# A change to a kernel

A Trainium2 kernel in raw Bass. Each change is traced through the code before it is run; then its result is given, and at the end why.

## The inputs

From the reference program:

~~~python
D_MODEL = 2048
BATCH = 1
SEQ = 256
DEPTH = 2
CHUNK = 64
Q_BLOCK = 128
N_A = DEPTH // 2
N_B = DEPTH - N_A
PLE_DIM = 256
RMS_EPS = 1e-6
NEG_INF = -1e30
SB_HEAD_DIM = 128
SB_HEADS = D_MODEL // SB_HEAD_DIM
SB_WIDTH = SB_HEADS * SB_HEAD_DIM
QK_NOPE_DIM = 128
QK_ROPE_DIM = 64
V_HEAD_DIM = 128
MLA_HEADS = D_MODEL // V_HEAD_DIM
Q_LORA_RANK = D_MODEL // 4
KV_LORA_RANK = D_MODEL // 4
MLA_WIDTH = MLA_HEADS * V_HEAD_DIM
QK_HEAD_DIM = QK_NOPE_DIM + QK_ROPE_DIM
ROPE_THETA = 10000.0
DEPTH_2 = 1
MIX_WIDTH = D_MODEL
ATTN_WIDTH = MIX_WIDTH // 2
CONV_WIDTH = MIX_WIDTH - ATTN_WIDTH
N_HEADS = 8
HEAD_DIM = ATTN_WIDTH // N_HEADS
QK_DIM = HEAD_DIM // 2
CONV_K = 3
D_FF = ((8 * D_MODEL + 3 * 256 - 1) // (3 * 256)) * 256
N_BUCKETS = 32
MAX_DISTANCE = 128
NORM_EPS = 1e-6
SUBLN_EPS = 1e-5
IN_COLS = 3 * ATTN_WIDTH + 3 * CONV_WIDTH
_drawn_inputs = setup_inputs
def setup_inputs(seed=0):
    out = dict(first_inputs(seed))
    for name, value in second_inputs(seed + 1).items():
        if name != "x":
            out[name + "_2"] = value
    return out
def setup_inputs(seed=0):
    import zlib
    import numpy as np
    out = dict(_drawn_inputs(seed))
    spreads = {}
    factors = {'lambda_q2_2': 8.0,
     'lambda_k2_2': 8.0,
     'subln_gain_2': 31.068,
     'conv_norm_gain_2': 22.538,
     'norm_ffn_post_2': 2.675,
     'lambda_q1_2': 64.0,
     'lambda_k1_2': 8.0}
    for name, (base, spread) in spreads.items():
        noise = np.random.default_rng([zlib.crc32(name.encode()), seed]).standard_normal(out[name].shape)
        drawn = base * np.exp(spread * noise) if base else spread * noise
        out[name] = __import__('jax').numpy.asarray(drawn.astype(out[name].dtype))
    for name, factor in factors.items():
        out[name] = (out[name] * factor).astype(out[name].dtype)
    return out
~~~

## The kernel

This version passes the check below. Parts that the changes do not touch are left out, as marked.

~~~python
import math
from contextlib import ExitStack
import numpy as np
import concourse.bass as bass
from concourse import mybir
F32 = mybir.dt.float32
F32R = mybir.dt.float32r
BF16 = mybir.dt.bfloat16
ALU = mybir.AluOpType
ACT = mybir.ActivationFunctionType
AX = mybir.AxisListType
P = 128
S = 256
D = 2048
KD = D // P
DFF = 5632
NRAW = 4
NSPL = 4
AHEAD = 4
CH = 1024
CONST = ["ident", "flip", "tri", "ones", "perm", "mask", "cos", "sin", "negA", "negB"]
CW = {"cos": 256, "sin": 256}
class Queue:
    def __init__(self, sem):
        self.sem, self.n, self.ops, self.seen = sem, 0, [], {}
    def wait(self, *tokens):
        for t in tokens:
            if t is None:
                continue
            if isinstance(t, list):
                self.wait(*t)
                continue
            sem, value = t
            if self.seen.get(sem, 0) < value:
                self.seen[sem] = value
                self.ops.append(lambda e, sem=sem, value=value: e.wait_ge(sem, value))
    def do(self, fn, *tokens, inc=True):
        self.wait(*tokens)
# ... lines 39 to 42 left out
        self.ops.append(lambda e: fn(e).then_inc(self.sem, 1))
        return (self.sem, self.n)
    def dma(self, fn, sem, value, *tokens):
        self.wait(*tokens)
        self.ops.append(lambda e: fn(e).then_inc(sem, 16))
# ... lines 48 to 51 left out
def build(nc, a, cst, onehot, out, stop=None):
    ctx = ExitStack()
    with ctx:
        BASE = 16512
        pos = [BASE]
        def at(name, shape, dt, off):
            return nc.alloc_sbuf_tensor_at(name, shape, dt, offset=off)
# ... lines 59 to 63 left out
        xT = sb("xT", [P, KD, S])
        H = sb("H", [P, KD, 2 * S], F32R)
        R1 = pos[0]
        O = at("O", [P, KD, 2 * S], F32R, R1)
        SL = [R1 + 32768 + 18432 * s for s in range(2)]
        qT = [at(f"qT{s}", [P, 4, S], F32, SL[s]) for s in range(2)]
        kT = [at(f"kT{s}", [P, 4, S], F32, SL[s] + 4096) for s in range(2)]
        Vn = [at(f"Vn{s}", [P, 2, 512], F32, SL[s] + 8192) for s in range(2)]
        gT = [at(f"gT{s}", [P, 4, S], F32, SL[s] + 12288) for s in range(2)]
        qR = [at(f"qR{s}", [P, 2, S], F32, SL[s] + 16384) for s in range(2)]
# ... lines 74 to 81 stand in the diff
        XN = at("XN", [P, 2, D], F32, SL[0])
        YN = at("YN", [P, 2, D], F32, R1)
        GN = at("GN", [P, 2, P], F32, SL[1])
        OH = at("OH", [32, 384], F32, SL[1] + 1024)
        RB = at("RB", [32, 8], F32, SL[1] + 2560)
        MR = at("MR", [1, 384], F32, SL[1] + 2592)
        BV = at("BV", [8, 384], F32, SL[1] + 4128)
        LM = at("LM", [1, 4, 64], F32, SL[1] + 5664)
        LP = at("LP", [1, 2, 64], F32, SL[1] + 6688)
        LS = at("LS", [1, 8], F32, SL[1] + 7200)
        NG = at("NG", [P, 2, P], F32, SL[1] + 7232)
        pos[0] = R1 + 69632
# ... lines 94 to 98 left out
        PN = sb("PN", [P, 2, S])
        RAW = sb("RAW", [P, NRAW, CH])
        WH = sb("WH", [P, NSPL, CH], F32R)
        WL = sb("WL", [P, NSPL, CH], F32R)
        C = {n: sb("c_" + n, [P, CW.get(n, P)]) for n in CONST[:8]}
        identb = sb("identb", [P, P], BF16)
        negb = [sb(f"negb{i}", [P, P], BF16) for i in range(2)]
        GAIN = sb("GAIN", [P, 256])
        NLAM = sb("NLAM", [P, 3])
# ... lines 108 to 110 left out
        RSX = sb("RSX", [P, S])
        RS = sb("RS", [P, S])
        RC = sb("RC", [P, 2])
        F1 = sb("F1", [P, 2, 384])
        F2 = sb("F2", [P, 2, 384])
        RV, RW = SQ[:, 0, :], SQ[:, 1, :]
# ... lines 117 to 122 stand in the diff
        bvd = nc.dram_tensor("bvd", (8, 384), F32, kind="Internal").ap()
        def sem(name):
            return ctx.enter_context(nc.semaphore(name))
        s_pe, s_act, s_dve = sem("s_pe"), sem("s_act"), sem("s_dve")
        s_raw = [sem(f"s_raw{i}") for i in range(NRAW)]
        s_in = [sem(f"s_in{i}") for i in range(16)]
        s_out = sem("s_out")
        def program(chunks_known):
            PE, AC, DV, SP, GP = Queue(s_pe), Queue(s_act), Queue(s_dve), Queue(None), Queue(None)
            chunks = []
            def V(fn, *t):
                return DV.do(fn, *t)
# ... lines 135 to 137 left out
            def act(o, i, f, *t, **kw):
                need = 1 if f in (ACT.Exp, ACT.Ln) else 2 if f in (ACT.Silu, ACT.Sigmoid) else table[0]
                if need == 1 and table[0] != 1:
                    AC.do(lambda e: e.preload_act_table_set("natural_log_exp_and_others"), inc=False)
                table[0] = need
                return A(lambda e: e.activation(o, i, f, **kw), *t)
            def tt(o, x, y, op, *t):
                return V(lambda e: e.tensor_tensor(o, x, y, op), *t)
            def ts(o, x, s1, s2, op0, op1, *t):
                if op1 is None:
                    return V(lambda e: e.tensor_scalar(o, x, s1, None, op0), *t)
                return V(lambda e: e.tensor_scalar(o, x, s1, s2, op0, op1), *t)
            def stt(o, x, s, y, op0, op1, *t):
                return V(lambda e: e.scalar_tensor_tensor(out=o, in0=x, scalar=s, in1=y, op0=op0, op1=op1), *t)
            def mm(o, l, r, start=False, *t, inc=False):
                return PE.do(lambda e: e.matmul(o, l, r, start=start, stop=True, skip_group_check=True), *t, inc=inc)
            def tr(o, i, *t, inc=False):
                idn = C["ident"][:, :] if i.shape[0] == P else C["ident"][0:i.shape[0], 0:i.shape[0]]
                return PE.do(lambda e: e.transpose(o, i, idn), *t, inc=inc)
            small = [0]
            def load(dst, src, q=None, *t):
                i = small[0]
                small[0] += 1
                return (q or GP).dma(lambda e: e.dma_start(dst, src), s_in[i], 16, *t)
# ... lines 162 to 165 left out
            def load_chunk():
                i = loaded[0]
                if i >= len(chunks_known):
                    return
                loaded[0] += 1
                slot = i % NRAW
                SP.wait(raw_free.get(i - NRAW))
                for off, n, src in chunks_known[i][0]:
                    dst = RAW[:, slot, off:off + n]
                    raw_count[slot] += 16
                    if len(src.shape) == 3:
                        dst = dst.rearrange("p (a b) -> p a b", a=src.shape[1])
                    raw_tok[i] = SP.dma(lambda e, dst=dst, src=src: e.dma_start(dst, src),
                                        s_raw[slot], raw_count[slot])
            def split_chunk():
# ... lines 181 to 186 left out
                th = act(hi, raw, ACT.Copy, raw_tok[i], spl_free.get(i - NSPL))
# ... lines 188 to 197 left out
            bg = []
            fg = []
            def step(q):
                while q:
                    try:
                        next(q[0])
                        return
                    except StopIteration:
                        q.pop(0)
            def bgstep():
                step(bg)
# ... lines 209 to 219 stand in the diff
            ring = [0]
            def take(n):
                b = ring[0]
                ring[0] = (b + n) % 6
                return b
            def dense(src, c0, nt, kts, xs, xt, per=2, natural=False, view=None):
                nk = len(kts)
                b0 = take(2 if natural else (nt + 1) // 2 * 2)
                w = nt * P
                toks = []
                for ci in range(0, nk, per):
# ... lines 231 to 237 left out
                    if chunks_known:
                        PE.wait(spl_tok[i])
# ... lines 240 to 242 left out
                    if natural:
                        if ci == 0:
                            PE.wait(bank_free[b0], bank_free[b0 + 1])
                        for j, k in enumerate(ks):
                            n = ci + j
                            PE.wait(xt(n))
# ... lines 249 to 257 left out
                    else:
                        for t in range(nt):
                            b = (b0 + t) % 6
                            if ci == 0:
                                PE.wait(bank_free[b])
                            for j, k in enumerate(ks):
                                n = ci + j
                                PE.wait(xt(n))
# ... lines 266 to 277 left out
            def release(b, tok, n=2):
                for i in range(n):
                    bank_free[b + i] = tok
# ... lines 281 to 286 left out
            tmp_free = [None, None]
            tmp_at = [0]
            def tmp():
                i = tmp_at[0]
                tmp_at[0] = 1 - i
                return i, TMP[i]
            def bc(ap, n=2):
                return ap.unsqueeze(1).broadcast_to([P, n, ap.shape[-1]])
            def split_x(src, dst, k0, n, dep, *war):
                th = act(dst[:, k0:k0 + n, 0:S], src, ACT.Copy, dep, *war)
                return tt(dst[:, k0:k0 + n, S:2 * S], src, dst[:, k0:k0 + n, 0:S].bitcast(F32),
                          ALU.subtract, th)
            st = {"first": True, "acc": None, "accfree": None, "sq": None, "rs": None}
            def sq_add(src, dep):
                if st["first"]:
                    st["acc"] = act(ACC[:, :, :], src, ACT.Square, dep, st["accfree"])
                    st["first"] = False
                    return st["acc"]
# ... lines 305 to 310 stand in the diff
                t = mm(ps[:, 6, 0:S], C["ones"][:, :], ACC[:, 1, :], inc=True)
                st["accfree"], st["first"] = t, True
                t = ts(RV, ps[:, 6, 0:S], 1.0 / dim, eps, ALU.mult, ALU.add, t)
                bank_free[6] = t
                st["sq"] = t = rsqrt(rs[:, :], RV, RW, t)
                if cols:
                    yield
                    yield
                    PE.wait(bank_free[7], t)
                    tr(ps[:, 7, 0:P], rs[:, 0:P])
                    t2 = tr(ps[:, 7, P:S], rs[:, P:S], inc=True)
                    t2 = V(lambda e: e.tensor_copy(RC[:, :], ps[:, 7, 0:S:P]), t2)
                    bank_free[7] = t2
                    t = [t, t2]
                done[0] = t
# ... lines 326 to 331 left out
            def rsqrt(o, v, w, dep):
                t = act(w, v, ACT.Ln, dep)
                t = act(o, w, ACT.Exp, t, scale=-0.5)
                t = stt(w, o, -0.5, o, ALU.mult, ALU.mult, t)
                t = tt(w, w, v, ALU.mult, t)
                return stt(o, w, 1.5, o, ALU.add, ALU.mult, t)
            def norm_to(src, g0, dst, n, r, *war):
                toks = {}
                for c in range(0, n, 2):
                    i, tm = tmp()
                    for j in range(2):
                        t = stt(tm[:, j, :], src[:, c + j, :], GAIN[:, g0 + c + j:g0 + c + j + 1], RS[:, :],
                                ALU.mult, ALU.mult, r, tmp_free[i])
                    t = split_x(tm[:, :, :], dst, c, 2, t, *war)
                    tmp_free[i] = t
# ... lines 347 to 358 stand in the diff
            for n in CONST:
                w = CW.get(n, P)
                if n in CONST[:8]:
                    cl.append((C[n][:, :], off, w))
                else:
                    cl.append((NG[:, CONST.index(n) - 8, :], off, w))
# ... lines 365 to 371 stand in the diff
                if gi[0] < P < gi[0] + rows:
                    gi[0] = P
                r = gi[0]
                gcol[name] = r
                gi[0] += rows
                load_rows.append((GN[r % P:r % P + rows, r // P, 0:src.shape[-1]], src))
# ... lines 378 to 380 left out
            t_g0 = load(load_rows[0][0], load_rows[0][1], AC)
# ... lines 382 to 399 left out
            t_p = load(PN[:, :, :], a["p"][0, 0].rearrange("(t p) d -> p t d", p=P))
            i = small[0]
            small[0] += 1
            for n_, (dst, src) in enumerate(load_rows[1:]):
                t_g = GP.dma(lambda e, dst=dst, src=src: e.dma_start(dst, src), s_in[i], 16 * (n_ + 1))
            nrow2 = gi[0] - P
            t_oh = load(OH[:, :], onehot[0:32, :])
            t_mr = load(MR[:, :], onehot[32:33, :])
            t_rb = load(RB[:, :], a["rel_bias_2"])
            i = small[0]
            small[0] += 1
# ... lines 411 to 419 stand in the diff
            bank_free[7] = t_g0
# ... lines 421 to 437 stand in the diff
                for k in range(2):
                    for t in range(2):
                        e_ = tr(ps[:, 7, k * S + t * P:k * S + (t + 1) * P], PN[:, t, k * P:(k + 1) * P],
                                inc=(k == 1 and t == 1))
                i, tm = tmp()
                t = V(lambda e: e.tensor_copy(tm[:, :, :], ps[:, 7, :].rearrange("p (k s) -> p k s", k=2)),
                      e_, tmp_free[i])
                bank_free[7] = t
                t = split_x(tm[:, :, :], CQ, 0, 2, t, *war)
                tmp_free[i] = t
                return [e_, t]
            def setup_late():
                yield from rstd_first()
                PE.wait(bank_free[7], t_g)
# ... lines 452 to 462 left out
                PE.wait(bank_free[6], t_oh, t_rb, t_mr)
# ... lines 464 to 476 left out
                t = V(lambda e: e.reciprocal(LS[:, 5:6], LS[:, 7:8]), t)
                t = tt(LS[:, 4:5], LS[:, 4:5], LS[:, 5:6], ALU.mult, t)
                t = stt(LS[:, 6:7], LS[:, 5:6], 1e-5, LS[:, 5:6], ALU.mult, ALU.mult, t)
                yield
                yield
                PE.wait(bank_free[7], t)
                t = mm(ps[:, 7, 0:3], C["ones"][0:1, :], LS[:, 4:7], True, inc=True)
                t = V(lambda e: e.tensor_copy(NLAM[:, :], ps[:, 7, 0:3]), t)
                bank_free[7] = t
                late["t"] = t
# ... lines 487 to 492 stand in the diff
            OB, o_war = [O], [None]
            o_tok = {}
            slot_pe = [None, None]
            f_free = {"F1": None, "F2": None}
            def pv(slot, vi, nb, w_tok, fin):
                for j in range(nb):
                    PE.wait(w_tok, fin)
                    vc = (vi + j) * P
                    mm(ps[:, 6 + j, 0:S], Vn[slot][:, 0, vc:vc + P], F1[:, j, 0:S], True)
                    t = mm(ps[:, 6 + j, P:S], Vn[slot][:, 1, vc:vc + P], F1[:, j, S:384], inc=(j == nb - 1))
                f_free["F1"] = t
                slot_pe[slot] = t
                return t
# ... lines 506 to 512 left out
            def attn_a(slot, h0, i0, toks):
                PE.wait(bank_free[6], bank_free[7], toks[0:2])
# ... lines 515 to 529 left out
                yield
                PE.wait(t)
                for j in range(2):
                    b = 6 + j
                    mm(ps[:, b, 0:384], C["tri"][:, :], F2[:, j, :])
                    mm(ps[:, b, P:S], C["negones"], F2[:, j, S:384])
                    for c in (0, S):
                        t = mm(ps[:, b, c:c + P], identb[:, :], negb[0][:, :], inc=(j == 1 and c == S))
                f_free["F2"] = t
                yield
# ... lines 540 to 547 stand in the diff
                t = V(lambda e: e.tensor_reduce(SM[:, 2:2 + n], ps[:, b0:b0 + n, P:384], AX.X, ALU.max))
                t = ts(SM[:, 4:8], SM[:, 0:4], -scale, None, ALU.mult, None, t)
                for j in range(n):
                    for q in range(2):
                        c0, c1 = (0, P) if q == 0 else (P, 384)
                        cc = 2 * q + j
                        tn = A(lambda e, j=j, c0=c0, c1=c1, cc=cc: e.activation(
                            F2[:, j, c0:c1], ps[:, b0 + j, c0:c1], ACT.Exp, bias=SM[:, 4 + cc:5 + cc],
                            scale=scale, accum_out=SM[:, 8 + cc:9 + cc]), t, f_free["F2"])
                t = V(lambda e: e.reciprocal(SM[:, 12:16], SM[:, 8:12]), tn)
                return t
            f_free["SM"] = None
            def turn(j, t):
                PE.wait(t)
# ... lines 562 to 564 left out
            def attn_b(slot, h0, i0, toks, kr_tok):
                PE.wait(bank_free[6], bank_free[7], toks[0:4], kr_tok)
# ... lines 567 to 579 left out
                for j in range(2):
                    for q in range(2):
                        c0, c1 = (0, P) if q == 0 else (P, 384)
                        cc = 12 + 2 * q + j
                        t = ts(F2[:, j, c0:c1], F2[:, j, c0:c1], SM[:, cc:cc + 1], None, ALU.mult, None, t)
                yield
                yield
                turn(0, t)
                t = turn(1, t)
                f_free["F2"] = t
# ... lines 590 to 597 stand in the diff
                for j in range(2):
                    b, r0 = 6 + j, 64 * j
                    q, k = qT[slot][r0:r0 + 64, i, :], kT[slot][r0:r0 + 64, i, :]
                    mm(ps[:, b, 0:P], q[:, 0:P], k[:, 0:P], True)
                    mm(ps[:, b, P:384], q[:, P:S], k)
                    mm(ps[:, b, 0:P], C["flip"][:, :], RT[:, h, P:S])
                    t = mm(ps[:, b, P:384], C["flip"][:, :], RT[:, h, :], inc=(j == 1))
                yield
                t = softmax(6, 2, 1.0, t)
                t2 = ts(SM[:, 0:2], SM[:, 13:16:2], NLAM[:, 0:1], None, ALU.mult, None, t)
                t2 = ts(SM[:, 2:4], SM[:, 12:16:2], NLAM[:, 1:2], None, ALU.mult, None, t2)
                for q in range(2):
                    c0, c1 = (0, P) if q == 0 else (P, 384)
                    t = ts(F2[:, 0, c0:c1], F2[:, 0, c0:c1], SM[:, 2 + q:3 + q], None, ALU.mult,
                           None, t2)
                for q in range(2):
                    c0, c1 = (0, P) if q == 0 else (P, 384)
# ... lines 615 to 619 stand in the diff
                yield
                t = act(F1[:, 0, :], ps[:, 6, 0:384], ACT.Copy, t, f_free["F1"])
                yield
                t = pv(slot, i, 1, t, toks)
                yield
                i_, tm = tmp()
                t = V(lambda e: e.tensor_copy(tm[:, 0, :], ps[:, 6, 0:S]), t, tmp_free[i_])
                release(6, t, 1)
                t = tt(tm[:, 1, :], tm[:, 0, :], tm[:, 0, :], ALU.mult, t)
                yield
                t = mm(ps[:, 7, 0:S], C["ones"][:, :], tm[:, 1, :], True, t, inc=True)
                t = ts(F1[:, 0, 0:S], ps[:, 7, 0:S], 1.0 / P, NLAM[:, 2:3], ALU.mult, ALU.add, t)
                release(7, t, 1)
                t = ts(F1[:, 0, 0:S], F1[:, 0, 0:S], 2.0 ** -63, None, ALU.max, None, t)
                t = rsqrt(tm[:, 1, :], F1[:, 0, 0:S], F1[:, 1, 0:S], t)
                s_ = gcol["sub"]
                t = stt(tm[:, 0, :], tm[:, 0, :], GAIN[:, s_:s_ + 1], tm[:, 1, :], ALU.mult, ALU.mult, t)
                th = act(O[:, h, 0:S], tm[:, 0, :], ACT.Copy, t)
                t = tt(O[:, h, S:2 * S], tm[:, 0, :], O[:, h, 0:S].bitcast(F32), ALU.subtract, th)
                tmp_free[i_] = t
                o_tok[h] = t
            def proj(src, c0, xs, xt, dst, nk=KD, scale=1.0, natural=False, free=None, wk=2, view=None, nt=4,
                     r=None, silu=False):
                toks = dense(src, c0, nt, list(range(nk)), xs, xt, natural=natural, view=view, per=wk)
                if natural:
                    b, t = toks[0]
                    if r is None:
                        t = act(dst, ps[:, b:b + 2, :], ACT.Copy, t, free)
                    else:
                        for j in range(2):
                            t = act(dst[:, j, :], ps[:, b + j, :], ACT.Copy, t, need(r, 0), free,
                                    scale=RC[:, j:j + 1])
                    release(b, t)
                    return t
                return finish(toks, dst, scale, free, r, silu)
# ... lines 655 to 672 left out
            def out_proj(src, kts, xs, xt, dst, first=True, last=True, free=None):
                for m in range(4):
# ... lines 675 to 683 left out
                    if last:
                        for n_, t in enumerate(outs):
                            sq_add(dst[:, 4 * m + 2 * n_:4 * m + 2 * n_ + 2, :], t)
            def residual(src, g0, r, toks, after):
                for c in range(0, KD, 2):
                    i, tm = tmp()
                    for j in range(2):
                        t = stt(tm[:, j, :], src[:, c + j, :], GAIN[:, g0 + c + j:g0 + c + j + 1], RS[:, :],
                                ALU.mult, ALU.mult, r, tmp_free[i])
                    t = tt(xT[:, c:c + 2, :], xT[:, c:c + 2, :], tm[:, :, :], ALU.add, t, st.get("xr"))
# ... lines 694 to 703 stand in the diff
                o_dead = (s_pe, PE.n)
                def pp(m):
                    toks = dense(wpp, 512 * m, 4, [0, 1], CQ, lambda n: need(late, "p")[1])
                    pp_tok.extend(finish(toks, PP[:, 4 * m:4 * m + 4, :], free=slot_pe[1]))
                def split_again(c, t):
# ... lines 709 to 718 stand in the diff
                    outs = summed(toks)
                    outs = [(i, tm, act(tm, tm, ACT.Sigmoid, t)) for i, tm, t in outs]
                    cs = [4 * m, 4 * m + 2]
                    outs = [(i, tm, tt(tm, tm, PP[:, c:c + 2, :], ALU.mult, t, pp_tok[c // 2]))
                            for c, (i, tm, t) in zip(cs, outs)]
                    for c, (i, tm, t) in zip(cs, outs):
                        t = tt(xT[:, c:c + 2, :], xT[:, c:c + 2, :], tm, ALU.add, t)
                        tmp_free[i] = t
                        then(c, h_tok, t, o_dead)
                        st["xr"] = sq_add(xT[:, c:c + 2, :], t)
# ... lines 729 to 735 stand in the diff
                if j >= 2:
                    need(o_tok, 4 * (j - 2) + 3)
                fr = [slot_pe[s]]
                if j == 1:
                    need(late, "t")
                    fr = [late["t"], late["bv"]]
# ... lines 742 to 750 stand in the diff
                                    lambda c, toks, t, w_: gained(c, gcol["kv"], H, toks, t, h_free))
# ... lines 752 to 758 stand in the diff
                        yield
                fg.append(make_hb())
                wd = a["w_dkv"]
                def latent(src, c0, xs, xt, gname, dst, cqd):
                    outs = proj(src, c0, xs, xt, RAWL, r=r_b)
                    for n_, t in enumerate(outs):
# ... lines 765 to 775 stand in the diff
                    i, tm = tmp()
                    t = tt(tm[:, 1, :], ps[:, 7, 0:S], C["sin"][:, :], ALU.mult, e_, tmp_free[i])
                    bank_free[7] = t
                    tc_ = tt(tm[:, 0, :], x, C["cos"][:, :], ALU.mult)
                    t = tt(dst, tm[:, 0, :], tm[:, 1, :], ALU.add, t, tc_)
# ... lines 781 to 787 stand in the diff
                    return [(j * P, 64, src), (j * P + 64, 64, src)]
                [(b, t)] = dense(None, 0, 1, list(range(KD)), H, lambda n: t_kv[n], per=8, view=view)
                hkv_dead = (s_pe, PE.n)
                t = sum_pair(KR[:, :].unsqueeze(1), b, t, n=1)
                t = tt(KR[:, :], KR[:, :], RSX[:, :], ALU.mult, t)
                bg.append(rope(KR[:, :], KR[:, :], t, kr))
                need(t_ckv, 3)
                bg.append(latent(a["w_in_b"][0], 0, O, lambda n: need(t_hb, n), "cq", CQ, t_cq))
                w_uq = a["w_uq"][0].rearrange("r (h e) -> r h e", e=192)
                o_tok.clear()
                OB[0], o_war[0] = H, hkv_dead
                for j in range(4):
# ... lines 800 to 802 left out
                    fr = [slot_pe[s]]
                    tk = proj(a["w_uk"], 512 * j, CKV, lambda n: t_ckv[n], kT[s], nk=4, free=fr)
                    tv = proj(a["w_uv"], 512 * j, CKV, lambda n: t_ckv[n], Vn[s][:, :, :], nk=4, natural=True,
                              free=fr)
# ... lines 807 to 809 left out
                    def group_g():
                        return proj(a["w_in_b"][0], 512 + 512 * j, O, lambda n: need(t_hb, n), gT[s],
                                    free=fr, r=r_b, silu=True)
                    if j == 0:
                        tg = group_g()
# ... lines 815 to 818 left out
                    if j > 0:
                        tg = group_g()
# ... lines 821 to 823 left out
                    for i0 in (0, 2):
                        def both(i0=i0, s=s, j=j, toks=[tk, tq, tr_, tv, tg], qq=qr):
                            yield from attn_b(s, 4 * j + i0, i0, toks, [kr[0], qq[0][0], qq[1][0]])
                        bg.append(both())
                cq_dead = (s_pe, PE.n)
                late.pop("p")
                def p_again():
                    late["p"] = p_split(t_p1, cq_dead)
                    yield
                bg.append(p_again())
                t_h2, dead = mixer_tail(1, a["w_out_b"][0], a["w_ple_proj"][1], a["w_ple_gate"][1],
# ... lines 835 to 841 stand in the diff
                for h in range(8):
                    src = bass.AP(bvd.tensor, h * 384, [[1, P], [1, S]])
                    rt_tok = GP.dma(lambda e, h=h, src=src: e.dma_start(RT[:, h, :], src), s_in[i], 16 * (h + 1))
                th2 = lambda n: t_h2[n]
                w = a["w_in_2"][0]
                o_tok.clear()
                OB[0], o_war[0] = O, dead
                for j in range(2):
                    fr = [slot_pe[j], st["xr"]]
                    tq = proj(w, 512 * j, H, th2, qT[j], scale=0.125, free=fr, r=r_c)
                    tk = proj(w, 1024 + 512 * j, H, th2, kT[j], free=fr, r=r_c)
                    tv = proj(w, 2048 + 512 * j, H, th2, Vn[j][:, :, :], natural=True, free=fr, r=r_c)
# ... lines 854 to 861 stand in the diff
                        g = GC[:, 2 * n_:2 * n_ + 2, :]
# ... lines 863 to 889 stand in the diff
                        o_tok[8 + c] = o_tok[9 + c] = t
                        yield
                bg.append(conv_norm())
                out_proj(a["w_out_2"][0], list(range(KD)), O, lambda n: need(o_tok, n), T)
                r = rstd_now(D, 1e-6)
                t_h3, r_d = {}, {}
                def h3(c, t):
# ... lines 897 to 903 stand in the diff
                wg, wu, wdn = a["w_gate_2"][0], a["w_up_2"][0], a["w_down_2"][0]
                acts_free = (s_pe, PE.n)
                for part, (f0, f1) in enumerate(((0, 6), (6, 11))):
                    a_tok = {}
                    for f in range(f0, f1):
                        toks = dense(wg, 512 * f, 4, list(range(KD)), H, th3)
                        need(t_h3, KD - 1)
                        sg = finish(toks, SG, r=r_d, silu=True)
                        toks = dense(wu, 512 * f, 4, list(range(KD)), H, th3)
                        for n_, (i, tm, t) in enumerate(summed(toks, r_d)):
# ... lines 914 to 936 left out
            for m in range(4):
                next(fin)
                next(fin)
                for t in range(2):
                    b = take(2)
                    PE.wait(bank_free[b], x_done[4 * m + 2])
                    for j in range(4):
                        e_ = tr(ps[:, b, j * P:(j + 1) * P], xT[:, 4 * m + j, t * P:(t + 1) * P], inc=(j == 3))
# ... lines 945 to 950 left out
            SP.wait(late["bv"], (s_out, nout))
            return chunks, PE, AC, DV, SP, GP
        chunks, *_ = program([])
        _, PE, AC, DV, SP, GP = program(chunks)
# ... lines 955 to 957 left out
        def _(e):
# ... lines 959 to 961 left out
        def _(e):
# ... lines 963 to 965 left out
        def _(e):
            AC.play(e)
        @block.gpsimd
        def _(e):
            GP.play(e)
        @block.sync
        def _(e):
# ... lines 973 to 1025 left out
~~~

## The check

Each version is built for the chip and then run in the instruction-level simulator with its race detector on. The run must end, and the outputs must be finite and agree with the reference within bounds. A version can fail by a data race, a semaphore race, a deadlock, NaN or inf, wrong values, a read of memory that it has not written, or a refusal by the build. The simulator fills memory that was never written with NaN and refuses most reads of bytes that still belong to an earlier tile. The race detector takes semaphore waits and drains, with what follows from them, as order. Queue order serves between TensorE's matmuls and transposes, except in the row-tile case below; on another engine it does not order a compute instruction's write after an earlier compute instruction's read, whatever the distance. It also counts as data races, when nothing orders them, two engines on one PSUM bank and 32-partition quadrant, reads included; two matmuls from different row tiles of one tiling mode into one bank and quadrant; and two Pool instructions in which different Q7 cores both read or both write the same 16 partitions, the cores being counted from each operand's start partition. A wait on an engine's compute instruction covers its earlier compute instructions. Most reads of SBUF or PSUM bytes last written under another tensor's name are refused, padding included.

## Change 1, to the kernel above

~~~diff
--- before.py
+++ after.py
@@ -74,8 +74,8 @@
         T = at("T", [P, KD, S], F32, SL[0])
         PP = at("PP", [P, KD, S], F32, SL[1])
         RAWL = at("RAWL", [P, 4, S], F32, SL[1])
-        GC = at("GC", [P, 4, S], F32, SL[0])
-        CT = at("CT", [P, 8, S], F32, SL[0] + 4096)
+        GC = at("GC", [P, 4, S], F32, SL[0] + 12288)
+        CT = [at(f"CT{m}", [P, 4, S], F32, SL[1 - m] + 12288 * (1 - m)) for m in range(2)]
         ACTS = at("ACTS", [P, 24, 2 * S], F32R, R1)
         T2 = at("T2", [P, KD, S], F32, R1 + 49152)
         SG = at("SG", [P, 4, S], F32, R1 + 65536)
@@ -117,6 +117,7 @@
         SM = sb("SM", [P, 16])
         NONES = sb("NONES", [P, P])
         C["negones"] = NONES[:, :]
+        print('free', 229344 - pos[0])
         if pos[0] > 229344:
             raise ValueError(f"SBUF over by {pos[0] - 229344}")
         ps = ctx.enter_context(nc.psum_tensor("ps", [P, 8, 512], F32))
@@ -209,11 +210,14 @@
             def drain():
                 while bg:
                     step(bg)
+            def at_once(q, gen, n=0):
+                for _ in range(n):
+                    next(gen)
+                q.append(gen)
             def need(d, n):
                 while n not in d:
-                    if fg:
-                        step(fg)
-                    else:
+                    step(fg)
+                    if n not in d:
                         step(bg)
                 return d[n]
             bank_free = {b: None for b in range(8)}
@@ -305,6 +309,10 @@
                 t = act(SQ[:, :, :], src, ACT.Square, dep, st["sq"])
                 st["acc"] = st["sq"] = tt(ACC[:, :, :], ACC[:, :, :], SQ[:, :, :], ALU.add, t, st["acc"])
                 return t
+            def later(n, gen):
+                for _ in range(n):
+                    yield
+                yield from gen
             def rstd(dim, eps, rs, done, cols=False):
                 PE.wait(bank_free[6], st["acc"])
                 mm(ps[:, 6, 0:S], C["ones"][:, :], ACC[:, 0, :], True)
@@ -347,12 +355,13 @@
                     toks[c] = toks[c + 1] = t
                 return toks
             def gained(c, g0, dst, toks, dep, *war):
-                i, tm = tmp()
                 for j in range(2):
-                    t = ts(tm[:, j, :], xT[:, c + j, :], GAIN[:, g0 + c + j:g0 + c + j + 1], None, ALU.mult, None,
-                           dep, tmp_free[i])
-                t = split_x(tm[:, :, :], dst, c, 2, t, *war)
-                tmp_free[i] = t
+                    g = GAIN[:, g0 + c + j:g0 + c + j + 1]
+                    th = act(dst[:, c + j, 0:S], xT[:, c + j, :], ACT.Copy, dep, *war, scale=g)
+                for j in range(2):
+                    g = GAIN[:, g0 + c + j:g0 + c + j + 1]
+                    t = stt(dst[:, c + j, S:2 * S], xT[:, c + j, :], g, dst[:, c + j, 0:S].bitcast(F32),
+                            ALU.mult, ALU.subtract, th)
                 toks[c] = toks[c + 1] = t
             off = 0
             cl = []
@@ -365,7 +374,11 @@
                 off += w
             t_ident = load(cl[0][0], cst[:, 0:P], SP)
             xr = a["x"].rearrange("a (t p) d -> p (a t) d", p=P)
-            t_x = [load(XN[:, :, 512 * m:512 * m + 512], xr[:, :, 512 * m:512 * m + 512], SP) for m in range(4)]
+            t_x = []
+            for m in range(4):
+                t_x.append(load(XN[:, :, 512 * m:512 * m + 512], xr[:, :, 512 * m:512 * m + 512], SP))
+                if chunks_known:
+                    load_chunk()
             gi = [0]
             gcol, load_rows = {}, []
             def grow(name, src, rows):
@@ -411,9 +424,6 @@
             for n_, nm in enumerate(["q1", "k1", "q2", "k2"]):
                 t_lm = GP.dma(lambda e, n_=n_, nm=nm: e.dma_start(LM[:, n_, :], a[f"lambda_{nm}_2"]), s_in[i],
                               16 * (n_ + 1))
-            if chunks_known:
-                for _ in range(NRAW):
-                    load_chunk()
             PE.wait(t_ident, t_g0)
             t = tr(ps[:, 7, 0:16], GN[0:16, 0, :], inc=True)
             t_g0 = V(lambda e: e.tensor_copy(GAIN[:, 0:16], ps[:, 7, 0:16]), t)
@@ -421,17 +431,23 @@
             t_h = {}
             def x_in():
                 for c in range(0, KD, 2):
-                    b = take(2)
+                    b = 4 + c // 2 % 2
+                    PE.wait(bank_free[b])
                     for j in range(2):
-                        PE.wait(bank_free[b + j])
                         for t in range(2):
-                            e_ = tr(ps[:, b + j, t * P:(t + 1) * P], XN[:, t, (c + j) * P:(c + j + 1) * P],
-                                    t_x[c // 4], inc=(j == 1 and t == 1))
-                    t_v = V(lambda e, b=b, c=c: e.tensor_copy(xT[:, c:c + 2, :], ps[:, b:b + 2, 0:S]), e_)
-                    release(b, t_v)
+                            e_ = tr(ps[:, b, j * S + t * P:j * S + (t + 1) * P],
+                                    XN[:, t, (c + j) * P:(c + j + 1) * P], t_x[c // 4], inc=(j == 1 and t == 1))
+                    t_v = V(lambda e, b=b, c=c: e.tensor_copy(
+                        xT[:, c:c + 2, :], ps[:, b, :].rearrange("p (j s) -> p j s", j=2)), e_)
+                    bank_free[b] = t_v
                     gained(c, gcol["pre0"], H, t_h, [t_v, t_g0])
-                    sq_add(xT[:, c:c + 2, :], t_v)
-            x_in()
+                    yield
+                for c in range(0, KD, 2):
+                    sq_add(xT[:, c:c + 2, :], None)
+                    if c % 4 == 2:
+                        yield
+                t_h["sq"] = True
+            at_once(fg, x_in(), 2)
             r_a, late = {}, {}
             def p_split(t_p, *war):
                 PE.wait(bank_free[7], t_p, *war)
@@ -487,6 +503,9 @@
                 yield
                 late["p"] = p_split(t_p)
             def rstd_first():
+                while "sq" not in t_h:
+                    yield
+                yield
                 PE.wait(t_cst)
                 yield from rstd(D, 1e-6, RSX, r_a, True)
             bg.append(setup_late())
@@ -540,8 +559,10 @@
                 t = act(F1[:, :, :], z, ACT.Exp, t)
                 yield
                 yield
-                t = pv(slot, i0, 2, t, toks)
-                yield
+                t = pv(slot, i0, 2, t, toks[:-1])
+                yield
+                while not toks[-1]:
+                    yield
                 gate_out(slot, i0, h0, t, toks)
             def softmax(b0, n, scale, t, lam=None):
                 V(lambda e: e.tensor_reduce(SM[:, 0:n], ps[:, b0:b0 + n, 0:P], AX.X, ALU.max), t, f_free["SM"])
@@ -590,8 +611,10 @@
                 yield
                 t = act(F1[:, :, :], ps[:, 6:8, 0:384], ACT.Copy, t, f_free["F1"])
                 yield
-                t = pv(slot, i0, 2, t, toks)
-                yield
+                t = pv(slot, i0, 2, t, toks[:-1])
+                yield
+                while not toks[-1]:
+                    yield
                 gate_out(slot, i0, h0, t, toks)
             def attn_c(slot, h, i, toks, rt_tok):
                 PE.wait(bank_free[6], bank_free[7], toks, rt_tok)
@@ -615,6 +638,8 @@
                     t = stt(F2[:, 0, c0:c1], F2[:, 1, c0:c1], SM[:, q:q + 1], F2[:, 0, c0:c1],
                             ALU.mult, ALU.add, t)
                 yield
+                yield
+                yield
                 t = turn(0, t)
                 f_free["F2"] = t
                 yield
@@ -622,21 +647,22 @@
                 yield
                 t = pv(slot, i, 1, t, toks)
                 yield
-                i_, tm = tmp()
-                t = V(lambda e: e.tensor_copy(tm[:, 0, :], ps[:, 6, 0:S]), t, tmp_free[i_])
+                av, sq, vv, ww = F2[:, 1, 0:S], F2[:, 0, 0:S], F1[:, 0, 0:S], F1[:, 1, 0:S]
+                t = V(lambda e: e.tensor_copy(av, ps[:, 6, 0:S]), t)
                 release(6, t, 1)
-                t = tt(tm[:, 1, :], tm[:, 0, :], tm[:, 0, :], ALU.mult, t)
-                yield
-                t = mm(ps[:, 7, 0:S], C["ones"][:, :], tm[:, 1, :], True, t, inc=True)
-                t = ts(F1[:, 0, 0:S], ps[:, 7, 0:S], 1.0 / P, NLAM[:, 2:3], ALU.mult, ALU.add, t)
+                t = tt(sq, av, av, ALU.mult, t)
+                yield
+                t = mm(ps[:, 7, 0:S], C["ones"][:, :], sq, True, t, inc=True)
+                yield
+                t = ts(vv, ps[:, 7, 0:S], 1.0 / P, NLAM[:, 2:3], ALU.mult, ALU.add, t)
                 release(7, t, 1)
-                t = ts(F1[:, 0, 0:S], F1[:, 0, 0:S], 2.0 ** -63, None, ALU.max, None, t)
-                t = rsqrt(tm[:, 1, :], F1[:, 0, 0:S], F1[:, 1, 0:S], t)
+                t = ts(vv, vv, 2.0 ** -63, None, ALU.max, None, t)
+                t = rsqrt(sq, vv, ww, t)
                 s_ = gcol["sub"]
-                t = stt(tm[:, 0, :], tm[:, 0, :], GAIN[:, s_:s_ + 1], tm[:, 1, :], ALU.mult, ALU.mult, t)
-                th = act(O[:, h, 0:S], tm[:, 0, :], ACT.Copy, t)
-                t = tt(O[:, h, S:2 * S], tm[:, 0, :], O[:, h, 0:S].bitcast(F32), ALU.subtract, th)
-                tmp_free[i_] = t
+                t = stt(av, av, GAIN[:, s_:s_ + 1], sq, ALU.mult, ALU.mult, t)
+                th = act(O[:, h, 0:S], av, ACT.Copy, t)
+                t = tt(O[:, h, S:2 * S], av, O[:, h, 0:S].bitcast(F32), ALU.subtract, th)
+                f_free["F1"] = f_free["F2"] = t
                 o_tok[h] = t
             def proj(src, c0, xs, xt, dst, nk=KD, scale=1.0, natural=False, free=None, wk=2, view=None, nt=4,
                      r=None, silu=False):
@@ -694,10 +720,6 @@
                     tmp_free[i] = t
                     after(c, t)
                     yield
-            def at_once(q, gen, n=0):
-                for _ in range(n):
-                    next(gen)
-                q.append(gen)
             def mixer_tail(l, w_out, wpp, wpg, then):
                 out_proj(w_out, list(range(KD)), OB[0], lambda n: need(o_tok, n), T, free=[t_v_last[0]])
                 pp_tok, x_tok = [], {}
@@ -709,10 +731,11 @@
                     t = split_x(xT[:, c:c + 2, :], O, c, 2, t, o_dead)
                     x_tok[c] = x_tok[c + 1] = t
                 pp(0)
+                pp(1)
                 r = rstd_now(D, 1e-6)
                 at_once(fg, residual(T, gcol[f"post{l}"], r, None, split_again), 1)
-                for m in range(1, 4):
-                    pp(m)
+                pp(2)
+                pp(3)
                 h_tok = {}
                 for m in range(4):
                     toks = dense(wpg, 512 * m, 4, list(range(KD)), O, lambda n: need(x_tok, n))
@@ -729,7 +752,7 @@
                 return h_tok, (s_pe, PE.n)
             t_v_last = [None]
             w = a["w_in_a"][0]
-            th_ = lambda n: t_h[n]
+            th_ = lambda n: need(t_h, n)
             qs = 128 ** -0.5
             for j in range(4):
                 s = j % 2
@@ -742,9 +765,10 @@
                 tq = proj(w, 512 * j, H, th_, qT[s], scale=qs, free=fr, r=r_a)
                 tk = proj(w, D + 512 * j, H, th_, kT[s], free=fr, r=r_a)
                 tv = proj(w, 2 * D + 512 * j, H, th_, Vn[s][:, :, :], natural=True, free=fr, r=r_a)
-                tg = proj(w, 3 * D + 512 * j, H, th_, gT[s], free=fr, r=r_a, silu=True)
+                tg = []
                 for i0 in (0, 2):
                     bg.append(attn_a(s, 4 * j + i0, i0, [tq, tk, tv, tg]))
+                tg += proj(w, 3 * D + 512 * j, H, th_, gT[s], free=fr, r=r_a, silu=True)
             h_free = (s_pe, PE.n)
             pn_free = need(late, "p")[0]
             t_kv, dead = mixer_tail(0, a["w_out_a"][0], a["w_ple_proj"][0], a["w_ple_gate"][0],
@@ -752,7 +776,7 @@
             if stop != "a":
                 t_p1 = load(PN[:, :, :], a["p"][1, 0].rearrange("(t p) d -> p t d", p=P), SP, pn_free)
                 r_b, t_hb, kr = {}, {}, {}
-                bg.append(rstd(D, 1e-6, RSX, r_b, True))
+                bg.append(later(2, rstd(D, 1e-6, RSX, r_b, True)))
                 def make_hb():
                     for c in range(0, KD, 2):
                         gained(c, gcol["pre1"], O, t_hb, None, dead)
@@ -765,11 +789,12 @@
                         sq_add(RAWL[:, 2 * n_:2 * n_ + 2, :], t)
                     def norm():
                         d = {}
-                        yield from rstd(512, 1e-6, RS, d)
+                        yield from later(2, rstd(512, 1e-6, RS, d))
                         for k_, v in norm_to(RAWL, gcol[gname], dst, 4, d[0]).items():
                             cqd[k_] = v
                     return norm()
                 def rope(x, dst, t, res):
+                    yield
                     PE.wait(bank_free[7], t)
                     e_ = mm(ps[:, 7, 0:S], C["perm"][:, :], x, True, inc=True)
                     yield
@@ -781,7 +806,6 @@
                     tmp_free[i] = t
                     res[0] = t
                 t_ckv, t_cq = {}, {}
-                need(r_b, 0)
                 bg.append(latent(wd, 0, H, lambda n: t_kv[n], "ckv", CKV, t_ckv))
                 def view(j, k):
                     src = wd[k * P:(k + 1) * P, 512:576]
@@ -835,7 +859,7 @@
                                         lambda c, toks, t, w_: gained(c, gcol["mixpre"], H, toks, t, w_))
             if stop not in ("a", "b"):
                 r_c = {}
-                bg.append(rstd(D, 1e-6, RSX, r_c, True))
+                bg.append(later(2, rstd(D, 1e-6, RSX, r_c, True)))
                 i = small[0]
                 small[0] += 1
                 GP.wait(late["bv"], late["p"][1], dead)
@@ -854,8 +878,7 @@
                     for i in range(4):
                         bg.append(attn_c(j, 4 * j + i, i, [tq, tk, tv], rt_tok))
                 for m in range(2):
-                    need(o_tok, 3)
-                    tg_ = proj(w, 4096 + 512 * m, H, th2, GC, free=[slot_pe[0]], r=r_c)
+                    tg_ = proj(w, 4096 + 512 * m, H, th2, GC, r=r_c)
                     outs = summed(dense(w, 5120 + 512 * m, 4, list(range(KD)), H, th2), r_c)
                     t_u = []
                     for n_, (i, tm, t) in enumerate(outs):
@@ -863,27 +886,30 @@
                         tmp_free[i] = t = tt(g, g, tm, ALU.mult, t, tg_)
                         t_u.append(t)
                     toks = dense(w, 3072 + 512 * m, 4, list(range(KD)), H, th2)
+                    if m == 1:
+                        need(o_tok, 3)
+                        DV.wait(slot_pe[0])
                     for n_ in range(2):
                         for jj in range(2):
                             ch = 4 * m + 2 * n_ + jj
-                            u, y = GC[:, 2 * n_ + jj, :], CT[:, ch, :]
+                            u, y = GC[:, 2 * n_ + jj, :], CT[m][:, 2 * n_ + jj, :]
                             cw = [GAIN[:, gcol[f"cw{q}"] + ch:gcol[f"cw{q}"] + ch + 1] for q in range(3)]
                             t = ts(y, u, cw[2], None, ALU.mult, None, t_u[n_])
                             t = stt(y[:, 1:S], u[:, 0:S - 1], cw[1], y[:, 1:S], ALU.mult, ALU.add, t)
                             t_y = stt(y[:, 2:S], u[:, 0:S - 2], cw[0], y[:, 2:S], ALU.mult, ALU.add, t)
                     for n_, (i, tm, t) in enumerate(summed(toks, r_c)):
-                        c2 = CT[:, 4 * m + 2 * n_:4 * m + 2 * n_ + 2, :]
+                        c2 = CT[m][:, 2 * n_:2 * n_ + 2, :]
                         tmp_free[i] = t = tt(c2, c2, tm, ALU.mult, t, t_y)
                         sq_add(c2, t)
                 h2_dead = (s_pe, PE.n)
                 def conv_norm():
                     d = {}
-                    yield from rstd(1024, 1e-6, RS, d)
+                    yield from later(2, rstd(1024, 1e-6, RS, d))
                     cn = gcol["cn"]
                     for c in range(0, 8, 2):
                         i, tm = tmp()
                         for j in range(2):
-                            t = stt(tm[:, j, :], CT[:, c + j, :], GAIN[:, cn + c + j:cn + c + j + 1], RS[:, :],
+                            t = stt(tm[:, j, :], CT[c // 4][:, c % 4 + j, :], GAIN[:, cn + c + j:cn + c + j + 1], RS[:, :],
                                     ALU.mult, ALU.mult, d[0], tmp_free[i])
                         t = split_x(tm[:, :, :], O, 8 + c, 2, t)
                         tmp_free[i] = t
@@ -897,7 +923,7 @@
                     gained(c, gcol["ffnpre"], H, t_h3, t, h2_dead)
                     st["xr"] = sq_add(xT[:, c:c + 2, :], t)
                     if c == KD - 2:
-                        bg.append(rstd(D, 1e-6, RSX, r_d))
+                        bg.append(later(1, rstd(D, 1e-6, RSX, r_d)))
                 at_once(fg, residual(T, gcol["mixpost"], r, None, h3), 1)
             if stop not in ("a", "b", "c"):
                 th3 = lambda n: need(t_h3, n)
~~~

### Trace

1. Hunks in order.
 - GC moves to SL[0]+12288. CT splits into CT[0] at SL[1]+12288 and CT[1] at SL[0].
 - A print of free bytes is added.
 - `at_once` moves up. `need` steps fg, then bg if the key is still missing.
 - `later` is added, which delays a generator.
 - `gained` drops tmp: ACT writes the high half with a gain scale, DVE writes the low half.
 - The x loads on SP are interleaved with four `load_chunk` calls.
 - `x_in` becomes a generator on banks 4 and 5, with its squares at the end. `rstd_first` waits for `"sq"`.
 - attn_a and attn_b wait for the gate late. attn_c uses F1/F2 instead of tmp and yields more.
 - pp(1) moves before `rstd_now`. `th_` uses `need`.
 - tg in layer A becomes a list filled later.
 - rstd calls are wrapped in `later`, rope gains a yield, and `need(r_b, 0)` goes.
 - The conv part uses the new GC/CT, with `need(o_tok, 3)` only at m=1.

2. Addresses. GC and each CT[m] take 4·256·4 = 4096 bytes. GC fills gT[0]'s bytes, CT[0] gT[1]'s and CT[1] qT[0]'s. attn_c reads only qT, kT, Vn and RT in its slots. RT's placement is left out, but its DMA waits for `late["p"][1]` and `dead`, and none of the shown names puts it in these bytes. No new `sb` call is made, so space does not grow.

3. GC at m=0: may T still be read there? T's last layer-1 reads are DVE `stt`s in `residual`. The earlier qT write waits for `st["xr"]`, an ACT token that follows them, and the dense read of H waits for t_h2, also later. Closed. At m=1, conv reads of GC from m=0 must precede the new write. The m=1 dense takes four of six ring banks, so it shares two with the 3072 dense. All conv ops precede the `summed` that releases those. With k outermost, PE waits for every bank in the first chunk, so even its first completion token follows the conv reads.

4. CT. CT[0] overlays PP and gT[1], whose last reads belong to layer B. DVE waits for `t_u[n_]`, a much later token. CT[1] lies where attn_c of slot 0 reads q: `need(o_tok, 3)` emits all four heads, and `DV.wait(slot_pe[0])` then covers the last pv and the score matmuls before it. T later overwrites CT[1] and GC: the out_proj matmuls wait for `o_tok[15]`, set after conv_norm's reads. SG at R1+65536 overlaps CT[0], and is written after that too.

5. `gained`. Copy with a [P,1] scale already stands in `proj` (`scale=RC[:, j:j+1]`), and an ACTIVATE takes a per-partition scale as the Trainium skill (ScalarE: Activation LUTs) states. Low half is xT·g − hi, the old value. Does ACT see xT and GAIN? In x_in it waits for `[t_v, t_g0]`. `make_hb` passes dep None, but ACT has already waited for the last xT add through `sq_add(xT[:, c:c + 2, :], t)`, later than all GAIN writes. `dead` orders the writes to O. The ACT reads of xT before a later DVE write: DVE's `stt` waits for `th`, the second copy, which covers both. DVE's own reads precede the `r` token that residual waits for. Closed.

6. x_in. Trips c=0 and c=2 use banks 4 and 5 at once; c=4 returns to 4 and waits for its copy. Four transposes of 128 columns fill 512 floats, one bank; DVE reads it as two by 256. The first dense takes banks 0–3, and its chunks call `need(t_h, n)`, which returns only once that part of H is emitted, up to c=14. The second dense begins at bank 4 and waits for `bank_free[4]`. XN shares bytes with qT[0]; the first qT write follows a PE token after all transposes, since the last chunk needs n=15. The squares pass None, yet ACT waited for every t_v in `gained`.

7. Build loops. `need(r_a, 0)` steps fg through the remaining square yields, then `"sq"` appears and rstd_first proceeds. In layer A, `while not toks[-1]: yield` holds until `tg += proj(...)` extends the same list. `need(o_tok, 4*(j-2)+3)` comes after the list for j−2 is filled; setup_late stands ahead of the attention in bg. Nothing in the tg projection needs a later bg result. In layer B tg is already complete. Runtime waits name tokens already emitted, so no cycle appears. The four early chunk loads match NRAW=4 and wait for nothing.

8. Does `later` let a new square reach ACC before its rstd reads it? r_b: the next `sq_add`, on RAWL, follows `proj(..., r=r_b)`. The body of `finish` is left out; natural `proj` uses `need(r, 0)`, and a use of r must obtain its token. ckv: `need(t_ckv, 3)` precedes the cq squares. cq: attention behind it in bg is needed by out_proj before T is squared. r_c: needed by tq. conv_norm: `o_tok` up to 15 is needed before T is squared. r_d: used by SG. No interleaving found. `need(r_b, 0)` is therefore replaced by the one in the use, and KR's RSX multiply follows it.

9. fg and bg now alternate. tmp held across a yield would be dangerous: `residual`, `conv_norm` and rope take and release it inside one step, and attn_c no longer takes it. Banks 6 and 7 are used by bg, one generator at a time, plus `rstd_now`, whose body is left out.

10. attn_c. F2[:,0] was read by `turn`; pv follows on PE, and av and sq are written after pv. F1 was read by pv; vv is written after the later ones matmul. Exp overwrites sq only after a chain from that matmul. The last DVE token goes to both `f_free` entries and also waits for `th`, ACT's read of av. The next head's Exp waits for F2 and its Copy for F1. The added yield before reading bank 7 admits no other bank 7 user, because bg runs this generator to its end.

11. pp(1) before `rstd_now` writes PP in slot 1 after out_proj has consumed every o_tok; it adds no square. RAWL over PP: the latent dense waits for all t_kv, emitted after the PP products.

12. No fault remains. The riskiest new access is CT[1] over qT[0], closed by `DV.wait(slot_pe[0])` after `need(o_tok, 3)`. Next is the ACT read of xT with dep None, closed by the preceding squares. The unseen bodies of `finish` and `rstd_now` leave some doubt. The forecast is a pass.

Verdict before the run: it passes the check (chance of passing: 85 in 100).

### Result

The version passed the check.

## Why change 1 passed

A near version failed with a data race:

~~~text
RaceCondition: Single-core race (core 0)
WRITE(TMP1_104) without proper synchronization with prior op READ(TMP1_104) which is DVE instruction #1076, but this WRITE is only synchronized with DVE instructions through #1071.
Prior Instruction I-15005 : DVE TensorTensor wait:S[s_dve]>=1074 out=[dt.float32@TMP1_104_set+256:[[512, 128], [1, 256]]] in=[dt.float32@TMP1_104_set:[[512, 128], [1, 256]], dt.float32@TMP1_104_set:[[512, 128], [1, 256]]] op=AluOpType.mult  update:S[s_dve]++1
[cut]
~~~

From that version to this one:

~~~diff
--- before.py
+++ after.py
@@ -648,19 +648,20 @@
                 t = pv(slot, i, 1, t, toks)
                 yield
-                i_, tm = tmp()
-                t = V(lambda e: e.tensor_copy(tm[:, 0, :], ps[:, 6, 0:S]), t, tmp_free[i_])
+                av, sq, vv, ww = F2[:, 1, 0:S], F2[:, 0, 0:S], F1[:, 0, 0:S], F1[:, 1, 0:S]
+                t = V(lambda e: e.tensor_copy(av, ps[:, 6, 0:S]), t)
                 release(6, t, 1)
-                t = tt(tm[:, 1, :], tm[:, 0, :], tm[:, 0, :], ALU.mult, t)
-                yield
-                t = mm(ps[:, 7, 0:S], C["ones"][:, :], tm[:, 1, :], True, t, inc=True)
-                t = ts(F1[:, 0, 0:S], ps[:, 7, 0:S], 1.0 / P, NLAM[:, 2:3], ALU.mult, ALU.add, t)
+                t = tt(sq, av, av, ALU.mult, t)
+                yield
+                t = mm(ps[:, 7, 0:S], C["ones"][:, :], sq, True, t, inc=True)
+                yield
+                t = ts(vv, ps[:, 7, 0:S], 1.0 / P, NLAM[:, 2:3], ALU.mult, ALU.add, t)
                 release(7, t, 1)
-                t = ts(F1[:, 0, 0:S], F1[:, 0, 0:S], 2.0 ** -63, None, ALU.max, None, t)
-                t = rsqrt(tm[:, 1, :], F1[:, 0, 0:S], F1[:, 1, 0:S], t)
+                t = ts(vv, vv, 2.0 ** -63, None, ALU.max, None, t)
+                t = rsqrt(sq, vv, ww, t)
                 s_ = gcol["sub"]
-                t = stt(tm[:, 0, :], tm[:, 0, :], GAIN[:, s_:s_ + 1], tm[:, 1, :], ALU.mult, ALU.mult, t)
-                th = act(O[:, h, 0:S], tm[:, 0, :], ACT.Copy, t)
-                t = tt(O[:, h, S:2 * S], tm[:, 0, :], O[:, h, 0:S].bitcast(F32), ALU.subtract, th)
-                tmp_free[i_] = t
+                t = stt(av, av, GAIN[:, s_:s_ + 1], sq, ALU.mult, ALU.mult, t)
+                th = act(O[:, h, 0:S], av, ACT.Copy, t)
+                t = tt(O[:, h, S:2 * S], av, O[:, h, 0:S].bitcast(F32), ALU.subtract, th)
+                f_free["F1"] = f_free["F2"] = t
                 o_tok[h] = t
             def proj(src, c0, xs, xt, dst, nk=KD, scale=1.0, natural=False, free=None, wk=2, view=None, nt=4,
~~~

The place most easily broken is the tail of `attn_c`, which `bg` runs in pieces between foreground work. The near version took `i_, tm = tmp()`, wrote `tm`, and then yielded before setting `tmp_free[i_] = t`. With two TMP buffers in rotation, a foreground user (`summed`) could take the same buffer during that yield, while `tmp_free` still held the older token.

The message fits this. The prior instruction is a DVE multiply that reads TMP1's first half twice and writes the second: `tt(tm[:, 1, :], tm[:, 0, :], tm[:, 0, :], ALU.mult, t)`. It is instruction #1076; a later write of TMP1 was synchronized only through #1071. The writer is not named; likely it is a foreground user emitted during the yield.

This version keeps the values in `av, sq, vv, ww`, slices of F2 and F1, which among the printed lines only the background attention generators touch. `f_free["F1"] = f_free["F2"] = t` makes the next Exp and Copy wait for the last DVE op, which itself waits for `th`. The rule, from the check's text: the race detector takes semaphore waits and drains, with what follows from them, as order; here the later write of TMP1 had no wait that covers the multiply's read. The unchanged kernel has the same yield with `tmp()` held; its different interleaving and waits likely protected it.

On a chip. No chip run of this version is shown, and a pass in the simulator leaves that open.

The trace in hindsight. Steps 9 and 10 decided it: step 9 says a tmp held across a yield would be dangerous and that "attn_c no longer takes it"; step 10 follows the F1/F2 waits.

Step 9's "take and release it inside one step" holds for rope: the kernel prints `i, tm = tmp()` and the diff `tmp_free[i] = t`, with no yield between them. Step 3's "shares two with the 3072 dense" recounts: with a ring of six and four banks each, two are shared.

Step 8 rested on the omitted body of `finish`, and step 9 on that of `rstd_now`. The pass settles those doubts for the simulator.

To carry over. When generators are interleaved with other emitters, check that no buffer from a shared rotation is held across a `yield` before its release token is recorded; if scratch moves to other buffers, check that their release tokens cover the last reader.
